# A change to a kernel

A Trainium2 kernel in raw Bass. Each change is traced through the code before it is run; then its result is given, and at the end why.

## The inputs

From the reference program:

~~~python
D_MODEL = 1024
BATCH = 1
SEQ = 512
DEPTH = 1
GRID_W = 64
CTX_LEN = 256
RET_HEADS = 8
RET_QK_DIM = 64
RET_V_DIM = 128
RET_QK_WIDTH = RET_HEADS * RET_QK_DIM
RET_V_WIDTH = RET_HEADS * RET_V_DIM
CHUNK = 128
ROPE_BASE = 10000.0
FOURIER_GROUPS = 4
FOURIER_GROUP_DIM = 128
FOURIER_WIDTH = FOURIER_GROUPS * FOURIER_GROUP_DIM
Q_OFF = 0
K_OFF = Q_OFF + RET_QK_WIDTH
V_OFF = K_OFF + RET_QK_WIDTH
G_OFF = V_OFF + RET_V_WIDTH
F_OFF = G_OFF + RET_V_WIDTH
IN_COLS = F_OFF + FOURIER_WIDTH
N_BRANCHES = 2
FFN_DIM = 2816
CONV_W = 3
N_MOD = 6
EPS = 1e-6
A_GROUPS = 8
A_WIDTH = 1024
A_GROUP_DIM = A_WIDTH // A_GROUPS
N_HEADS = 16
N_KV_HEADS = 4
HEAD_DIM = 64
B_WIDTH = N_HEADS * HEAD_DIM
KV_WIDTH = N_KV_HEADS * HEAD_DIM
WINDOW = 128
BLOCK = 128
N_EXPERTS = 16
CAPACITY_FACTOR = 2
D_EXPERT = 2048
OFF_U = 0
OFF_VA = OFF_U + A_WIDTH
OFF_Q = OFF_VA + A_WIDTH
OFF_K = OFF_Q + B_WIDTH
OFF_VB = OFF_K + KV_WIDTH
OFF_GATE = OFF_VB + KV_WIDTH
_drawn_inputs = setup_inputs
def setup_inputs(seed=0):
    out = dict(first_inputs(seed))
    for name, value in second_inputs(seed + 1).items():
        if name != "x":
            out[name + "_2"] = value
    return out
def setup_inputs(seed=0):
    import zlib
    import numpy as np
    out = dict(_drawn_inputs(seed))
    spreads = {}
    factors = {'b_mod': 4.787,
     'norm1_w': 4.223,
     'b_branch_gate': 8.0,
     'norm2_w': 3.28,
     'conv_b': 8.0,
     'ctx_2': 8.0,
     'c_ctx_2': 6.144,
     'b_ada_2': 5.752,
     'norm1_g_2': 8.0,
     'b_merge_gate_2': 8.0,
     'gmlp_ln_g_2': 8.0,
     'gmlp_ln_b_2': 8.0,
     'b_spatial_2': 8.0,
     'attn_sink_2': 8.0,
     'w_proj_b_2': 3.289,
     'norm2_g_2': 8.0}
    for name, (base, spread) in spreads.items():
        noise = np.random.default_rng([zlib.crc32(name.encode()), seed]).standard_normal(out[name].shape)
        drawn = base * np.exp(spread * noise) if base else spread * noise
        out[name] = __import__('jax').numpy.asarray(drawn.astype(out[name].dtype))
    for name, factor in factors.items():
        out[name] = (out[name] * factor).astype(out[name].dtype)
    return out
~~~

## The kernel

This version passes the check below. Parts that the changes do not touch are left out, as marked.

~~~python
from contextlib import ExitStack
import numpy as np
import concourse.bass as bass
from concourse import mybir
F32 = mybir.dt.float32
F32R = mybir.dt.float32r
ALU = mybir.AluOpType
ACT = mybir.ActivationFunctionType
AX = mybir.AxisListType
P = 128
D = 1024
KT = D // P
# ... lines 13 to 27 left out
NH, NKV, HD = 16, 4, 64
# ... lines 29 to 42 left out
for _name, _w in (("ident", 128), ("mask", 256), ("iota", 64),
# ... lines 44 to 48 left out
def window(i):
    n = i % TT
    b0, b1 = max(n - 1, 0), min(n + 2, TT)
    return i // TT, n, b0, b1, b1 - b0 + CT
def masked(n):
    return [(0, 0)] * (n > 0) + [(min(n, 1) + 1, 1)] * (n < TT - 1)
# ... lines 55 to 60 left out
def turn_bank(i, u):
    return 6 + (u + (window(i)[4] == 4)) % 2
def turns_before(i, by):
    return sum(min(window(j)[4], ACT_TURNS) if by == "A" else max(window(j)[4] - ACT_TURNS, 0)
               for j in range(i))
class Banks:
    def __init__(self):
        self.tiles, self.where, self.units = [], {}, []
    def add(self, name, by, width=1):
# ... lines 70 to 81 left out
    def before(self, name):
        _, _, u, _, w = self.tiles[self.where[name]]
        need = {}
        for v in range(u, u + w):
            for back in range(v - 8, -1, -8):
                if self.units[back] is not None:
                    _, by, _, nth, _ = self.tiles[self.units[back]]
# ... lines 89 to 91 left out
def plan_banks():
    b = Banks()
    def norm(tag):
        b.add(tag, "A")
        b.add((tag, "wide"), "D")
# ... lines 97 to 102 left out
    b.add(("n1", "wide"), "D")
# ... lines 104 to 108 left out
    for i in range(8):
        if i == 4:
            b.add(("nc", "wide"), "D")
# ... lines 112 to 151 left out
    for k in range(KT // 2):
        if k == 2:
            b.add(("n3", "wide"), "D")
        b.add(("cT2", k), "AD"[k % 2])
    for n in range(KT):
# ... lines 157 to 159 left out
        if n >= 6:
            b.add(("nf1" if n == 6 else "nc2", "wide"), "D")
# ... lines 162 to 197 left out
def build_two_blocks(nc, x, c, ctx, w_mod, w_in, ret_decay_f, ret_decay_b, w_ret_out, w_four_out,
# ... lines 199 to 204 left out
    with es:
        def sb(name, *shape):
            return es.enter_context(nc.sbuf_tensor(name, [P, *shape], F32))
# ... lines 208 to 214 left out
        xT = sb("xT", KT, L)
        cst = sb("cst", NCONST)
        mean_ones = sb("mean_ones", P + 1)
        cols = sb("cols", 4, P)
        mod_cols, mod_cols2 = sb("mod_cols", 48, 2), sb("mod_cols2", 48, 2)
        scale_a = sb("scale_a", 3, KT)
        sc_pad = sb("sc_pad", KT, 32)
        small = sb("small", 160)
        ps = es.enter_context(nc.psum_tensor("ps", [P, 8 * 512], F32))
        def const(name):
            a, b = CONST[name]
            return cst[:, a:b]
        ident = const("ident")
        eps_col = small[:, 0:1]
        def at(off, *dims, rounded=False):
            n = int(np.prod(dims))
            assert off + n <= AW, (off, n)
            v = (arena_r if rounded else arena)[:, off:off + n]
            if len(dims) == 2:
                v = v.rearrange("p (a b) -> p a b", a=dims[0])
            if len(dims) == 3:
                v = v.rearrange("p (a b c) -> p a b c", a=dims[0], b=dims[1])
            if len(dims) == 4:
                v = v.rearrange("p (a b c d) -> p a b c d", a=dims[0], b=dims[1], c=dims[2])
            return v
        def slot(i, k):
            return slots[i % SLOTS][:, :].rearrange("p (k n) -> p k n", k=k)
        names = """landed0 landed1 landed2 landed3 landed4 landed5 landed6 landed7 chunk_free tile_full freed_a freed_d consts_in
            vecs_in half_low x_squared_odd ctx_in ctx_t_in first_mods bcast_in dve_chain pool_chain ones_ready silu_ready mods_ready high_ready low_ready
            loads_turn merged_high merged_low branch_high branch_low act_high act_low h_plain
# ... lines 245 to 251 stand in the diff
            yg_ready tok_full tok_squared tok_root tok_recip out_ready rows_in mod_landed0 mod_landed1 mod_landed2""".split()
        S = {n: es.enter_context(nc.semaphore(n)) for n in names}
        FREED = {"A": S["freed_a"], "D": S["freed_d"]}
        def tile(name):
            w = banks.tiles[banks.where[name]][4]
            k = banks.bank(name)
            return ps[:, k * 512:k * 512 + 512 * w]
        filled = []
        def claim(pe, name):
            for by, count in banks.before(name):
                pe.wait_ge(FREED[by], count)
            return tile(name)
        def fill(name, last):
            assert banks.where[name] == len(filled), name
            filled.append(name)
            last.then_inc(S["tile_full"], 1)
        def wait_full(eng, name):
            eng.wait_ge(S["tile_full"], banks.where[name] + 1)
            return tile(name)
        evacuated = {"A": 0, "D": 0}
        def free(name, by, last):
            _, b, _, nth, _ = banks.tiles[banks.where[name]]
            evacuated[by] += 1
            assert b == by and nth == evacuated[by], name
            if last is None:
                nc.vector.sem_inc(FREED[by], 1)
            else:
                last.then_inc(FREED[by], 1)
        def wait_freed(eng, name):
            _, by, _, nth, _ = banks.tiles[banks.where[name]]
# ... lines 282 to 402 left out
        branch_lows = {t: [at(o, k, L, rounded=True) for o, k in v] for t, v in branches.items()}
        norm_tags = ["n1", "nc", "n2", "n3", "nf1", "nc2", "n4"]
        sq8 = at(0, KT, L)
        merged_low = {"m1": at(5120, KT, L, rounded=True), "m2": at(8192, KT, L, rounded=True)}
# ... lines 407 to 427 left out
        hc_highs = [at(0, 4, LC, rounded=True), at(9216, 4, LC, rounded=True)]
        hc_low = at(10240, KT, LC, rounded=True)
# ... lines 430 to 458 left out
        act_low_v = at(0, FT, L, rounded=True)
        act_highs = [at(14336, 4, L, rounded=True), h_high, h_low, at(11264, 2, L, rounded=True)]
        def act_high(k):
            return act_highs[(k + 4) // 8][:, k if k < 4 else (k - 4) % 8, :]
        conv = at(11264, 4, L)
        gelu_a = at(13312, 2, L)
        hc2 = at(14336, KT, LC)
        hc2_slot = high_slot(split.index(chunk_at["in2", 5]))
        hc2_high = slots_r[hc2_slot][:, 0:KT * LC].rearrange("p (k n) -> p k n", k=KT)
        hc2_low = at(14336, KT, LC, rounded=True)
        hc2_parts = (lambda k, a, b: hc2_high[:, k, a:b], lambda k, a, b: hc2_low[:, k, a:b])
        ug = at(0, KT, L)
        va = at(4096, TT, D)
        ln_rows = at(8192, 2, D)
        bs_rows = at(10240, NG, P)
        ws_t = at(11264, NG, P)
        ws_raw = at(12288, NG, P)
        mixed = at(13312, 2, L)
        stats = at(16384, TT, 16)
        q2 = at(4096, KT, L)
        kdup = at(8192, NKV, L)
        krot = at(10240, 2, L)
        rope_cs2 = at(11264, 2, L)
        raw2 = at(12288, 2, L)
        rcos2 = at(13312, 2, L)
        rsin2 = at(16384, 2, L)
        vb = at(11264, TT, NKV * HD)
        kcdup = at(10240, NKV, LC)
        vcx = at(12288, CT, NKV * HD)
        spare, spare_r = slots[high_slot(gate_split - 1)], slots_r[high_slot(gate_split - 1)]
        PW = 5 * P
# ... lines 490 to 497 stand in the diff
        wsel_ts = [at(15360 + 512 * i, L) for i in range(2)]
        xe = at(12288, KT, P)
        y_sb = at(13312, D)
        rt_work = hT[:, 0, :]
        aff_t = hT[:, 1, :]
        rank = at(16384, L)
        chosen = hT[:, 2, :]
        aff = at(17408, TT, NE)
        rt_small = at(17472, 64)
        slot_of = at(17536, TT, NE)
        top8 = at(17600, 8)
        chosen_tok = at(17664, TT, NE)
        route_bias = rt_small[:, 16:32]
        perm_cols = rt_small[:, 32:48].rearrange("p (v r j) -> p v r j", v=2, r=2)
        slot_w = rt_small[:, 48:50]
        hmid = hT[:, 0:4, :].rearrange("p a b -> p (a b)")
        hmid_t = hT[:, 4:8, :].rearrange("p a b -> p (a b)").rearrange("p (k n) -> p k n", k=16)
        def turned_at(it):
            return 4 if it == PAIRS - 1 else 0
        def weighed_at(it):
            return 6 if it == PAIRS - 1 else 0
        g2_row, final_row = at(0, D), at(D, D)
        out_sb = slots[0][:, :].rearrange("p (t d) -> p t d", t=TT)
        squared = slots[1][:, :].rearrange("p (t d) -> p t d", t=TT)
        tok_sums = small[:, 48:52]
        decay = small[:, 8:24]
        sink = small[:, 24:40]
        ea = small[:, 64:80]
        lg = small[:, 80:96]
        qcol = small[:, 96:108].rearrange("p (a b) -> p a b", a=3)
# ... lines 528 to 535 left out
        def _(sp):
# ... lines 537 to 614 left out
        def _(pe):
# ... lines 616 to 661 left out
            def turn(name, parts):
                t = claim(pe, name)
                for o, src in parts:
                    rows = src.shape[0]
                    last = pe.transpose(t[:, o:o + rows], src, ident[0:rows, 0:rows])
# ... lines 667 to 685 left out
            def spread(m, tag, width):
                pe.wait_ge(S["recip_ready"], m + 1)
                t = claim(pe, (tag, "wide"))
                for j in range(width // P):
                    last = pe.matmul(t[:, j * P:(j + 1) * P], recip[:, j:j + 1].broadcast_to([P, P]), ident,
                                     start=True, stop=True)
                fill((tag, "wide"), last)
            def mod_turn(tag, c):
                wait_freed(pe, (tag, c))
                t = claim(pe, (tag, "T", c))
                for j in range(4):
                    last = pe.matmul(t[:, 2 * j:2 * j + 2], m_sb[:, c % 2, j * P:(j + 1) * P],
                                     const("modsel"), start=True, stop=True)
# ... lines 699 to 883 left out
            norm(4, "nf1", L, lambda: feature_tiles(("in2", 1), [("u", 6)], h_parts, c0=2 * P), 6)
            feature_tiles(("in2", 1), [("u", 7)], h_parts, c0=3 * P)
            spread(5, "nc2", LC)
            for hh in range(2):
                token_tiles(("in2", 2 + hh), [("va", hh, t) for t in range(TT)], h_parts)
            pe.wait_ge(S["stage2_in"], 16 * 4)
            for i in range(2):
                turn(("ws", i), [(j * P, ws_raw[:, 4 * i + j, :]) for j in range(4)])
            feature_tiles(("in2", 4), [("q2", 0)], h_parts)
            wait_freed(pe, ("ws", 1))
            for cc in range(TT):
                pe.wait_ge(S["ln_ready"], cc + 1)
                for g in range(NG):
                    t = claim(pe, ("mix", g)) if cc == 0 else tile(("mix", g))
                    last = pe.matmul(t[:, cc * P:(cc + 1) * P], va[:, cc, g * P:(g + 1) * P], ws_t[:, g, :],
                                     start=True, stop=True)
                    if cc == TT - 1:
                        fill(("mix", g), last)
            feature_tiles(("in2", 4), [("q2", i) for i in range(1, 4)], h_parts, c0=P)
            feature_tiles(("in2", 5), [("q2", 4 + i) for i in range(4)], h_parts)
            feature_tiles(("in2", 6), [("k2", i) for i in range(2)], h_parts)
            token_tiles(("in2", 6), [("vb", t) for t in range(TT)], h_parts, c0=256, width=256)
            pe.wait_ge(S["h_ready"], 5 * KT)
            feature_tiles(("in2", 6), [("kc2", 1)], hc2_parts, width=LC, c0=P)
            feature_tiles(("in2", 6), [("kc2", 0)], hc2_parts, width=LC)
            token_tiles(("in2", 6), [("vc2", 0)], hc2_parts, c0=256, width=256)
            def att_scores(i, p):
                kv, n, b0, b1, nb = window(i)
                w = (b1 - b0) * P
                if i:
                    pe.wait_ge(S["exp_done"], 4 * (i - 1) + 2 * p + 2)
# ... lines 915 to 930 stand in the diff
                        if whole and j:
                            continue
                        if j:
                            pe.wait_ge(S["as_half"], 2 * i + p + 1)
                        k0, k1 = j * P, LC if whole else (j + 1) * P
                        last = pe.matmul(ps[:, c + w + k0:c + w + k1], q2[o:o + 64, 2 * kv + p, n * P:(n + 1) * P],
                                         kcdup[o:o + 64, kv, k0:k1], start=True, stop=True)
                        if k1 == LC:
                            last.then_inc(S["as_full"], 1)
            def att_turn(i, u):
                nb = window(i)[4]
                if u >= nb:
                    return
                pe.wait_ge(S["exp_done"], 4 * i + (4 * u + 3) // nb + 1)
                if u >= 2 and u - 2 < ACT_TURNS:
                    pe.wait_ge(S["at_kept_a"], turns_before(i, "A") + u - 1)
                elif u >= 2:
                    pe.wait_ge(S["at_kept_d"], turns_before(i, "D") + u - 1 - ACT_TURNS)
                elif u == 0 and i:
                    pe.wait_ge(S["at_kept_a"], turns_before(i, "A"))
                    pe.wait_ge(S["at_kept_d"], turns_before(i, "D"))
                if turn_bank(i, u) == 7 and u < 2 and i >= 2:
                    pe.wait_ge(S["pv_free"], i - 1)
                t = ps[:, turn_bank(i, u) * 512:(turn_bank(i, u) + 1) * 512]
                for x in range(4):
                    r, b = divmod(4 * u + x, nb)
                    last = pe.transpose(t[:, x * P:(x + 1) * P],
                                        probs2[(4 * i + r) % 6][:, b * P:(b + 1) * P], ident)
                last.then_inc(S["at_full"], 1)
            def att_values(i):
                kv, n, b0, b1, nb = window(i)
                pe.wait_ge(S["at_kept_a"], turns_before(i + 1, "A"))
                pe.wait_ge(S["at_kept_d"], turns_before(i + 1, "D"))
                if i + 1 < UNITS and turn_bank(i + 1, 3) == 7:
                    pe.wait_ge(S["at_kept_d"], turns_before(i + 1, "D") + 1)
                elif i + 1 < UNITS:
                    pe.wait_ge(S["at_kept_a"], turns_before(i + 2, "A"))
                else:
                    pe.wait_ge(S["pv_free"], i)
                t = ps[:, 7 * 512:8 * 512]
                pt = prob_ts[i % 2][:, 0:4 * nb * P].rearrange("p (a g b q) -> p g b a q", a=2, g=2, b=nb)
                for b in range(nb):
                    vals = vb[:, b0 + b, :] if b < b1 - b0 else vcx[:, b - (b1 - b0), :]
                    for g in range(2):
                        pe.matmul(t[64 * g:64 * g + 64, 0:256].rearrange("p (a q) -> p a q", a=2),
                                  vals[:, kv * HD:(kv + 1) * HD], pt[:, g, b, :, :],
                                  start=(b == 0), stop=(b == nb - 1))
                pe.wait_ge(S["r_ready"], i + 1)
                for a in range(2):
                    for g in range(2):
                        r = 2 * a + g
                        last = pe.matmul(t[64 * g:64 * g + 64, 256 + a * P:256 + (a + 1) * P],
                                         rden[:, i % 2, r:r + 1].broadcast_to([P, 64]), ident,
                                         start=True, stop=True)
                        if a == 1:
                            last.then_inc(S["pv_full"], 1)
            def first_gate(n):
# ... lines 988 to 994 stand in the diff
            for i in range(UNITS + 2):
                if i == UNITS // 2:
                    pe.wait_ge(S["kdup_ready"], 2)
                    wait_freed(pe, ("kc2", 1))
                if i < UNITS:
                    att_scores(i, 0)
                if i == 1:
                    wait_freed(pe, ("kc2", 1))
                    wait_freed(pe, ("vc2", 1))
                if i == UNITS:
                    pe.wait_ge(S["exp_done"], 4 * UNITS)
                    first_gate(0)
                if 0 < i <= UNITS:
                    att_turn(i - 1, 0)
                    att_turn(i - 1, 1)
                if i < UNITS:
                    att_scores(i, 1)
                if i == 0:
                    token_tiles(("in2", 6), [("vc2", 1)], hc2_parts, c0=256, width=256, t0=1)
                if 0 < i <= UNITS:
                    for u in range(2, 5):
                        att_turn(i - 1, u)
                if i == UNITS + 1:
                    first_gate(1)
                if i >= 2:
                    att_values(i - 2)
            first_gate(2)
            pe.wait_ge(S["pv_free"], UNITS)
            merge("m2")
            out_proj("out2", "m2", 6, "n4")
# ... lines 1025 to 1033 left out
            for t in range(TT):
                last = pe.transpose(a[0:NE, t * P:(t + 1) * P], aff[:, t, :], ident)
# ... lines 1036 to 1041 left out
            for r in range(2):
                for g in range(2):
                    for i, src in enumerate((scale_a[:, 2, g:KT:2], mod_cols2[:, 24 + g:24 + KT:2, 0])):
                        last = pe.matmul(v[64 * g:64 * g + 64, i, r, :], ident[:, r:P:2], src, start=True, stop=True)
# ... lines 1046 to 1048 left out
            for t in range(TT):
                last = pe.transpose(a[:, t * NE:(t + 1) * NE], chosen[0:NE, t * P:(t + 1) * P], ident[0:NE, 0:NE])
# ... lines 1051 to 1053 left out
            for t in range(TT):
                last = pe.transpose(a[:, t * NE:(t + 1) * NE], rank[0:NE, t * P:(t + 1) * P], ident[0:NE, 0:NE])
            fill("slotT", last)
            def expert_chunk(it, m, rows):
                sl = m % ESLOTS
                loads = sum(queued_parts(n) for n in range(sl, NCH, RAW)) if sl < RAW else int(sl in [i for i, _ in early.values()])
# ... lines 1060 to 1062 left out
            def bank(b, n=1):
                return ps[:, b * 512:(b + n) * 512]
# ... lines 1065 to 1077 left out
            def widen(it, j, first, full):
# ... lines 1079 to 1085 left out
                b0 = 0 if first == 0 else 4
                for r in range(2):
                    start, stop = j + r == 0, j == STEPS - 1 and r == 1
                    for n in range(FQ):
                        la = pe.matmul(bank(b0 + n)[0:64, :], xe[:, 2 * j + r, 0:64],
                                       wa[:, r, n * 512:(n + 1) * 512], start=start, stop=stop)
                        lb = pe.matmul(bank(b0 + n)[64:128, :], xe[:, 2 * j + r, 64:128],
# ... lines 1093 to 1102 left out
            def scatter(it, b0):
                pe.wait_ge(S["y_ready"], 2 * it + 2)
                for d in range(KT):
                    if d >= 4:
                        pe.wait_ge(S["x_added"], KT * it + d - 3)
                    pe.matmul(bank(b0 + d % 4), y_sb[:, d * P:(d + 1) * P], wsel_ts[it % 2],
                              start=True, stop=True).then_inc(S["sc_full"], 1)
            def weigh(it):
                b0 = weighed_at(it)
                pe.wait_ge(S["hmt_ready"], FQ * it + (FQ if b0 else 2))
                if it == 0:
                    pe.wait_ge(S["rank_masked"], 1)
                for t in range(TT):
                    pe.matmul(bank(b0 + 1)[:, 0:2], sels[it % 2][:, t, :], aff[:, t, 2 * it:2 * it + 2],
                              start=(t == 0), stop=(t == TT - 1))
                for e in range(2):
                    pe.matmul(bank(b0)[64 * e:64 * e + 64, :],
                              ident[0:NE, 2 * it + e:2 * it + e + 1].broadcast_to([NE, 64]),
                              rank[0:NE, :], start=True, stop=True).then_inc(S["wsel_full"], 1)
            def turn_hidden(it, n):
                pe.wait_ge(S["hm_ready"], FQ * it + n + 1)
                for r in range(4):
                    last = pe.transpose(bank(n + turned_at(it))[:, r * P:(r + 1) * P],
                                        hmid[:, n * 512 + r:(n + 1) * 512:4], ident)
                last.then_inc(S["hmt_full"], 1)
            def spread_rows(it):
                pe.wait_ge(S["x_added"], KT * it)
                for i, src in enumerate((mod_cols2[:, 40:48, 0], cols[:, 3, V1["final"]:V1["final"] + KT])):
                    for k in range(KT):
                        last = pe.matmul(bank(4 + 2 * i, 2)[:, k * P:(k + 1) * P],
                                         src[:, k:k + 1].broadcast_to([P, P]), ident, start=True, stop=True)
                    last.then_inc(S["rows_full"], 1)
            def turn_rest(t):
                for k in range(KT):
                    pe.matmul(bank(TOKEN_BANKS[t], 2)[:, k * P:(k + 1) * P], xT[:, k, t * P:(t + 1) * P], ident,
# ... lines 1138 to 1199 left out
        def _(act_e):
            A = act_e.activation
            def copy_out(name, dst, func=ACT.Copy, width=512, **kw_):
# ... lines 1203 to 1241 left out
            def round_h(nth, k, high, src):
                act_e.wait_ge(S["h_plain"], KT * nth + k + 1)
                A(high(k, 0, src.shape[2]), src[:, k, :], ACT.Copy).then_inc(S["h_rounded"], 1)
            issued = [0]
            def prepare(name):
                for i in next_splits(issued, name):
# ... lines 1248 to 1253 left out
                    A(slots_r[high_slot(i)][:, 0:n], slots[sl][:, 0:n], ACT.Copy).then_inc(S["high_ready"], 1)
# ... lines 1255 to 1258 left out
            def half_high(kind, i, q):
# ... lines 1260 to 1263 left out
                c = slice(q * SLOT // 2, (q + 1) * SLOT // 2)
                A(slots_r[high_slot(at_split)][:, c], slots[split[at_split] % RAW][:, c], ACT.Copy).then_inc(
# ... lines 1266 to 1279 left out
            def rope_raw(tag, i, g, rawbuf, scale):
# ... lines 1281 to 1283 left out
                copy_out((tag, i), rawbuf[i] if g < 8 else rawbuf[:, i % 2, :], ACT.Copy, scale=scale)
            def branch_highs(tag, p, ks):
                for k in ks:
                    A((h_high, h_low)[p][:, k, :], branch_views[tag][p][:, k, :], ACT.Copy).then_inc(
                        S["branch_high"], 1)
            def merge_gates(tag, vi):
                for i, (kind, part, nq) in enumerate(MERGE):
# ... lines 1291 to 1314 left out
                    if i == 7:
                        wait_full(act_e, (tag, "proj", "a", 1, 3))
                        for k in range(KT):
                            act_e.wait_ge(S["merged_ready"], (0 if tag == "m1" else KT) + k + 1)
                            A(h_high[:, k, :], merge_views[tag][0][:, k, :], ACT.Copy).then_inc(S["merged_high"], 1)
# ... lines 1320 to 1382 left out
            def g_high(q):
# ... lines 1384 to 1389 left out
                c = slice(q * SLOT // 4, (q + 1) * SLOT // 4)
                A(slots_r[high_slot(g_split)][:, c], slots[split[g_split] % RAW][:, c], ACT.Copy).then_inc(
                    S["g_quarter"], 1)
            def keep_head(j, g):
# ... lines 1394 to 1397 left out
                free(("o", j, g), "A", A(obuf[:, 2 * j + g, :], t, ACT.Copy))
# ... lines 1399 to 1460 left out
            def round_act(k):
                act_e.wait_ge(S["act_ready"], k + 1 if k < FT - 2 else FT)
                A(act_high(k), act[:, k, :], ACT.Copy).then_inc(S["act_high"], 1)
# ... lines 1464 to 1485 left out
            def first_high(q):
# ... lines 1487 to 1489 left out
                c = slice(q * SLOT // 4, (q + 1) * SLOT // 4)
                A(slots_r[high_slot(first_in2)][:, c], slots[split[first_in2] % RAW][:, c], ACT.Copy).then_inc(
# ... lines 1492 to 1511 left out
            half_high("in2", 1, 0)
            half_high("in2", 1, 1)
            issued[0] = first_in2 + 2
            square_tiles(4, xT, L)
            for n in range(KT):
                if n % 4 == 0:
                    prepare(("in2", n // 4))
                if n == 6:
                    norm_root(4, "nf1", L)
                if n == 7:
                    act_e.wait_ge(S["ctx_squared"], 1)
                    token_root(5, ctx_sums, CT)
                copy_out(("u", n), ug[:, n, :], ACT.Gelu_apprx_tanh)
            norm_affine(5, hc2, LC, lambda k: scale_a[:, 1, k:k + 1], lambda k: mod_cols2[:, k, 1:2])
            for hh in range(2):
                prepare(("in2", 2 + hh))
                for t in range(TT):
                    copy_out(("va", hh, t), va[:, t, hh * 512:(hh + 1) * 512], ACT.Gelu_apprx_tanh)
                    if hh:
                        act_e.wait_ge(S["ln_stats"], t + 1)
                        A(stats[:, t, 14:15], stats[:, t, 13:14], ACT.Sqrt, bias=eps_col).then_inc(S["ln_root"], 1)
            for i in range(2):
                copy_out(("ws", i), ws_t[:, 4 * i:4 * i + 4, :].rearrange("p a b -> p (a b)"))
            for i in range(8):
                if i == 4:
                    prepare(("in2", 5))
                rope_raw("q2", i, 8 + i, raw2, HD ** -0.5)
                if i == 0:
                    prepare(("in2", 4))
            wait_full(act_e, last_tile["in2", 5])
            for k in range(KT):
# ... lines 1543 to 1550 stand in the diff
            act_e.wait_ge(S["kdup_ready"], 1)
            t = wait_full(act_e, ("kc2", 0))
            for kv in range(2):
                for o in (0, 64):
                    last = A(kcdup[o:o + 64, kv, :], t[64 * kv:64 * kv + 64, 0:LC], ACT.Copy)
            free(("kc2", 0), "A", last)
            copy_out(("vc2", 0), vcx[:, 0, :], width=256)
            def att_exp(i, p):
                kv, n, _, _, nb = window(i)
                act_e.wait_ge(S["nm_ready"], 2 * i + p + 1)
                for g in range(2):
                    r = 2 * p + g
                    c = 3 * 512 * p + g * nb * P
                    j = 4 * i + r
                    if j >= 6:
                        before, rb = divmod(j - 6, 4)
                        nbb = window(before)[4]
                        upto = (rb * nbb + nbb - 1) // 4 + 1
                        act_e.wait_ge(S["at_full"], sum(window(x)[4] for x in range(before)) + upto)
                    if i >= 2:
                        act_e.wait_ge(S["r_ready"], i - 1)
                    A(probs2[j % 6][:, 0:nb * P], ps[:, c:c + nb * P], ACT.Exp,
                      bias=neg_m[:, i % 2, r:r + 1], accum_out=den[:, i % 2, r:r + 1]).then_inc(S["exp_done"], 1)
            def att_sink(i):
                act_e.wait_ge(S["sink_arg"], i + 1)
                act_e.wait_ge(S["exp_done"], 4 * i + 4)
                A(sink_e[:, i % 2, :], sink_t[:, i % 2, :], ACT.Exp).then_inc(S["sink_exp"], 1)
            def att_keep(i, u):
                act_e.wait_ge(S["at_full"], sum(window(x)[4] for x in range(i)) + u + 1)
                A(prob_ts[i % 2][:, 512 * u:512 * u + 512], ps[:, turn_bank(i, u) * 512:(turn_bank(i, u) + 1) * 512],
                  ACT.Copy).then_inc(S["at_kept_a"], 1)
            def gate_high(q):
# ... lines 1583 to 1586 left out
                c = slice(q * SLOT // 4, (q + 1) * SLOT // 4)
                last = A(slots_r[high_slot(gate_split)][:, c], slots[split[gate_split] % RAW][:, c], ACT.Copy)
# ... lines 1589 to 1617 left out
            free("affT", "A", A(aff_t[0:NE, :], wait_full(act_e, "affT")[0:NE, :], ACT.Copy))
# ... lines 1619 to 1624 left out
            def keep_gathered(it):
                for d in range(4):
# ... lines 1627 to 1631 left out
                    last = A(xe[:, d, :], ps[:, 6 * 512 + d * P:6 * 512 + (d + 1) * P], ACT.Identity,
# ... lines 1633 to 1637 left out
            for it in range(PAIRS):
                free_before = LOOP_FREE + it * PAIR_CHUNKS
                if it == PAIRS - 1:
                    for i, dst in enumerate((g2_row, final_row)):
                        act_e.wait_ge(S["rows_full"], i + 1)
                        for hh in range(2):
                            A(dst[:, hh * 512:(hh + 1) * 512], ps[:, (4 + 2 * i + hh) * 512:(5 + 2 * i + hh) * 512],
                              ACT.Copy).then_inc(S["rows_kept"], 1)
                for n in range(FQ):
# ... lines 1647 to 1650 left out
                    A(hmid[:, n * 512:(n + 1) * 512], ps[:, n * 512:(n + 1) * 512], ACT.Silu).then_inc(
                        S["silu_done"], 1)
                for n in range(FQ):
                    act_e.wait_ge(S["hmt_full"], FQ * it + n + 1)
                    A(hmid_t[:, 4 * n:4 * n + 4, :].rearrange("p a b -> p (a b)"),
                      ps[:, (turned_at(it) + n) * 512:(turned_at(it) + n + 1) * 512], ACT.Copy).then_inc(
                          S["hmt_ready"], 1)
                if it + 1 < PAIRS:
                    keep_gathered(it + 1)
                    act_e.wait_ge(S["chunk_free"], free_before + PAIR_CHUNKS)
                    for hh in range(2):
                        A(y_sb[:, hh * 512:(hh + 1) * 512], ps[:, (4 + hh) * 512:(5 + hh) * 512],
                          ACT.Copy).then_inc(S["y_ready"], 1)
            A(small[:, 4:5], eps_col, ACT.Sqrt)
            for t in range(TT):
                act_e.wait_ge(S["tok_full"], 2 * t + 2)
                b = TOKEN_BANKS[t]
                A(squared[:, t, :], ps[:, b * 512:(b + 2) * 512], ACT.Square,
# ... lines 1669 to 1673 left out
        def _(ve):
            chained = [0]
            def link(ins):
                chained[0] += 1
                ins.then_inc(S["dve_chain"], 1)
                ve.wait_ge(S["dve_chain"], chained[0])
            def wide(v, *shape):
                return v.broadcast_to(list(shape))
# ... lines 1682 to 1689 left out
            def half_low(kind, i, q):
                at_split = split.index(chunk_at[kind, i])
                ve.wait_ge(S["quarter_high"], QUARTERS[kind, i] + q + 1)
                c = slice(q * SLOT // 2, (q + 1) * SLOT // 2)
# ... lines 1694 to 1717 left out
            def mod_columns(tag, c):
                cc, vi = (mod_cols, 0) if tag == "mod1" else (mod_cols2, 3)
                b = cols[:, vi, V1["b_mod"] + 4 * c:V1["b_mod"] + 4 * c + 4]
                if (tag, c) in ROW_MODS:
# ... lines 1722 to 1724 left out
                    link(ve.tensor_tensor(v, v, wide(b.unsqueeze(2), P, 4, n), ALU.add))
# ... lines 1726 to 1729 left out
                free((tag, "T", c), "D", ve.tensor_tensor(v, t, wide(b.unsqueeze(3), P, 2, 2, 2), ALU.add))
# ... lines 1731 to 1737 left out
            def mod_scales(tag, which):
                cc, vi = (mod_cols, 0) if tag == "mod1" else (mod_cols2, 3)
                for i in which:
# ... lines 1741 to 1743 left out
                    if tag == "mod2" and i == 0:
                        link(last)
# ... lines 1746 to 1748 left out
            def norm_recip(m, tag, width):
# ... lines 1750 to 1754 left out
                if m:
                    wait_full(ve, (norm_tags[m - 1], "wide"))
                ve.reciprocal(recip[:, 0:n], root[:, 0:n]).then_inc(S["recip_ready"], 1)
            def norm_scale(m, tag, src, dst, width, weight=None, split_h=None):
                r = wait_full(ve, (tag, "wide"))[:, 0:width]
# ... lines 1760 to 1771 left out
                free((tag, "wide"), "D", None)
            def rope_halves(tag, i, g, cs, rawbuf, rsinbuf, rcosbuf, dst):
# ... lines 1774 to 1781 left out
                link(last)
                ve.wait_ge(S["rope_cos"], g + 1)
                ve.tensor_tensor(dst, rsinbuf[:, i % 2, :], rcosbuf[:, i % 2, :], ALU.add).then_inc(S["q_ready"], 1)
            def centred(name, dst):
                t = wait_full(ve, name).rearrange("p (h e) -> p h e", e=DV)
                link(ve.tensor_reduce(negmean[:, 0:4], t, AX.X, ALU.add))
                link(ve.tensor_scalar(negmean[:, 4:8], negmean[:, 0:4], -1.0 / DV, None, ALU.mult))
                free(name, "D", ve.tensor_tensor(dst.rearrange("p (h e) -> p h e", e=DV), t,
                                                 wide(negmean[:, 4:8].unsqueeze(2), P, 4, DV), ALU.add))
# ... lines 1791 to 1832 left out
            def projected(tag, cc):
                prepare((tag, 0))
                if tag == "out2":
                    ve.wait_ge(S["router_in"], 16)
                    ve.tensor_tensor(sc_pad[:, :, NE:2 * NE], sc_pad[:, :, 0:NE],
                                     wide(scale_a[:, 2, :].unsqueeze(2), P, KT, NE), ALU.mult).then_inc(
# ... lines 1839 to 1864 left out
            def first_low(q):
                c = slice(q * SLOT // 2, (q + 1) * SLOT // 2)
# ... lines 1867 to 1896 left out
            link(last)
# ... lines 1898 to 1904 left out
            for d in range(2):
                for t in range(CT):
                    ve.tensor_tensor(kw[:, d, t, :].rearrange("p (h e) -> p h e", e=DK),
                                     kc[:, t, :].rearrange("p (h e) -> p h e", e=DK),
                                     wide(ctxw[:, d, t, :].unsqueeze(2), P, H1, DK), ALU.mult).then_inc(
# ... lines 1910 to 1922 left out
                        free("S", "D", ve.tensor_copy(state[:, :, :, :].rearrange("p d j e -> p (d j e)"), ss))
            def finish_head(j, g):
                wait_freed(ve, ("var", j, g))
                link(ve.reciprocal(rinvs[j][g], rinvs[j][g]))
# ... lines 1927 to 1942 left out
            for q in range(4):
                ve.wait_ge(S["g_quarter"], q + 1)
                c = slice(q * SLOT // 4, (q + 1) * SLOT // 4)
# ... lines 1946 to 1995 left out
            for j in range(UPN):
                for n in range(4):
# ... lines 1998 to 2000 left out
                    link(ve.scalar_tensor_tensor(conv[:, n, 1:L], t[:, 0:L - 1], cols[:, 1, f:f + 1],
# ... lines 2002 to 2026 left out
            for n in range(KT):
                residual([("down", n)], 40, mod_cols, n)
                for q in {0: (0,), KT - 1: (1, 2, 3)}.get(n, ()):
                    ve.wait_ge(S["quarter_high"], QUARTERS["in2", 0] + q + 1)
                    c = slice(q * SLOT // 4, (q + 1) * SLOT // 4)
# ... lines 2032 to 2057 left out
            for t in range(TT):
# ... lines 2059 to 2061 left out
                link(last)
                ve.bn_aggr(stats[:, t, 12:14], stats[:, t, 0:12]).then_inc(S["ln_stats"], 1)
                ve.wait_ge(S["ln_stats"], t + 1)
                link(ve.tensor_scalar(stats[:, t, 15:16], stats[:, t, 12:13], -1.0, None, ALU.mult))
                link(ve.scalar_tensor_tensor(va[:, t, :], va[:, t, :], stats[:, t, 15:16], ln_rows[:, 0, :],
                                             ALU.add, ALU.mult))
                ve.wait_ge(S["ln_root"], t + 1)
                link(ve.reciprocal(stats[:, t, 14:15], stats[:, t, 14:15]))
                ve.scalar_tensor_tensor(va[:, t, :], va[:, t, :], stats[:, t, 14:15], ln_rows[:, 1, :],
                                        ALU.mult, ALU.add).then_inc(S["ln_ready"], 1)
            for g in range(NG):
                t = wait_full(ve, ("mix", g)).rearrange("p (c q) -> p c q", q=P)
                if g >= 2:
                    ve.wait_ge(S["ya_ready"], g - 1)
                free(("mix", g), "D", ve.tensor_tensor(
                    mixed[:, g % 2, :].rearrange("p (c q) -> p c q", q=P), t,
                    wide(bs_rows[:, g, :].unsqueeze(1), P, TT, P), ALU.add))
            ve.wait_ge(S["ya_ready"], NG)
            for i in range(8):
                if i % 4 == 0:
                    prepare(("in2", 4 + i // 4))
                rope_halves("q2", i, 8 + i, rope_cs2, raw2, rsin2, rcos2, q2[:, i, :])
            for k in range(KT):
                low_h(4, k, *hc2_parts, hc2)
            for i in range(2):
                rope_halves("k2", i, 16 + i, rope_cs2, raw2, rsin2, rcos2, krot[:, i, :])
            ve.wait_ge(S["q_ready"], 18)
            for kv in range(NKV):
                for o in (0, 64):
                    last = ve.tensor_copy(kdup[o:o + 64, kv, :],
                                          krot[64 * (kv % 2):64 * (kv % 2) + 64, kv // 2, :])
                if kv % 2:
# ... lines 2094 to 2101 stand in the diff
                if i >= 2:
                    ve.wait_ge(S["sink_exp"], i - 1)
                ve.scalar_tensor_tensor(neg_m[:, i % 2, 2 * p:2 * p + 2], tops[:, p, :], -1.0, nsink[:, h:h + 2],
                                        ALU.mult, ALU.min).then_inc(S["nm_ready"], 1)
                if p:
                    ve.wait_ge(S["nm_ready"], 2 * i + 2)
                    ve.tensor_tensor(sink_t[:, i % 2, :], neg_m[:, i % 2, :], sink[:, 4 * kv:4 * kv + 4],
                                     ALU.add).then_inc(S["sink_arg"], 1)
            def att_recip(i):
                ve.wait_ge(S["sink_exp"], i + 1)
                if i >= 2:
                    ve.wait_ge(S["pv_full"], 2 * (i - 1))
                link(ve.tensor_tensor(rden[:, i % 2, :], den[:, i % 2, :], sink_e[:, i % 2, :], ALU.add))
                ve.reciprocal(rden[:, i % 2, :], rden[:, i % 2, :]).then_inc(S["r_ready"], 1)
            def att_keep(i, u):
                if u >= window(i)[4]:
                    return
                ve.wait_ge(S["at_full"], sum(window(x)[4] for x in range(i)) + u + 1)
                ve.tensor_copy(prob_ts[i % 2][:, 512 * u:512 * u + 512],
                               ps[:, turn_bank(i, u) * 512:(turn_bank(i, u) + 1) * 512]).then_inc(S["at_kept_d"], 1)
            def att_out(i):
                kv, n = window(i)[:2]
                t = ps[:, 7 * 512:8 * 512].rearrange("p (m a q) -> p m a q", m=2, a=2)
                v = q2[:, 2 * kv:2 * kv + 2, n * P:(n + 1) * P]
                ve.wait_ge(S["pv_full"], 2 * (i + 1))
                link(ve.tensor_copy(v, t[:, 0, :, :]))
                ve.tensor_tensor(v, v, t[:, 1, :, :], ALU.mult).then_inc(S["pv_free"], 1)
            def gate_low(q):
                sl = split[gate_split] % RAW
                ve.wait_ge(S["high_ready"], gate_split + 1)
                c = slice(q * SLOT // 4, (q + 1) * SLOT // 4)
                last = ve.tensor_tensor(slots_r[sl][:, c], slots[sl][:, c],
# ... lines 2134 to 2136 left out
            def late_context_keys():
                ve.wait_ge(S["kdup_ready"], 2)
                t = wait_full(ve, ("kc2", 1))
                for kv in (2, 3):
                    for o in (0, 64):
                        last = ve.tensor_copy(kcdup[o:o + 64, kv, :], t[64 * (kv % 2):64 * (kv % 2) + 64, 0:LC])
# ... lines 2143 to 2164 left out
            wait_full(ve, ("nc2", "wide"))
# ... lines 2166 to 2169 left out
            free("router", "D", ve.tensor_tensor(aff, r, wide(recip[:, 0:TT].unsqueeze(2), P, TT, NE), ALU.mult))
            wait_freed(ve, "router")
            link(ve.tensor_tensor(aff, aff, wide(route_bias.unsqueeze(1), P, TT, NE), ALU.add))
            link(ve.tensor_reduce(top, aff, AX.X, ALU.max))
            ve.tensor_tensor(aff, aff, wide(top.unsqueeze(2), P, TT, NE), ALU.subtract).then_inc(
                S["row_ready"], 1)
            ve.wait_ge(S["aff_exp"], 1)
            link(ve.tensor_reduce(rt_small[:, 4:8], aff, AX.X, ALU.add))
            link(ve.reciprocal(rt_small[:, 4:8], rt_small[:, 4:8]))
            ve.tensor_tensor(aff, aff, wide(rt_small[:, 4:8].unsqueeze(2), P, TT, NE), ALU.mult).then_inc(
                S["aff_ready"], 1)
            src = wait_full(ve, "affT")[0:NE, :]
            for i in range(CAP // 8):
                link(ve.max(top8[0:NE, :], src))
# ... lines 2184 to 2188 left out
                else:
                    link(ins)
# ... lines 2191 to 2202 left out
            def select(it):
                if it >= 2:
                    ve.wait_ge(S["wsel_full"], 2 * (it - 1))
                for e in range(2):
                    last = ve.tensor_tensor(sels[it % 2][:, :, 64 * e:64 * e + 64],
                                            wide(const("iota").unsqueeze(1), P, TT, CAP),
                                            wide(slot_of[:, :, 2 * it + e].unsqueeze(2), P, TT, CAP), ALU.is_equal)
                last.then_inc(S["sel_ready"], 1)
            def keep_gathered(it):
# ... lines 2212 to 2214 left out
                for d in range(4, 8):
                    j, r = divmod(d, 2)
                    last = ve.tensor_scalar(xe[:, d, :], ps[:, 6 * 512 + d * P:6 * 512 + (d + 1) * P],
# ... lines 2218 to 2220 left out
            def weighed(it):
# ... lines 2222 to 2224 left out
                b0 = weighed_at(it)
                ve.tensor_copy(slot_w[0:64, 0:1], bank(b0 + 1)[0:64, 0:1])
                link(ve.tensor_copy(slot_w[64:128, 0:1], bank(b0 + 1)[64:128, 1:2]))
                ve.tensor_scalar(wsel_ts[it % 2], bank(b0), const("slotcol"), slot_w[:, 0:1],
                                 ALU.is_equal, ALU.mult).then_inc(S["wsel_ready"], 1)
            def bank(b):
                return ps[:, b * 512:(b + 1) * 512]
# ... lines 2232 to 2235 left out
            def add_scattered(it, b0):
                for d in range(KT):
                    ve.wait_ge(S["sc_full"], KT * it + d + 1)
                    b = b0 + d % 4
                    ve.scalar_tensor_tensor(xT[:, d, :], ps[:, b * 512:(b + 1) * 512],
                                            mod_cols2[:, 40 + d, 0:1], xT[:, d, :],
                                            ALU.mult, ALU.add).then_inc(S["x_added"], 1)
            for it in range(PAIRS):
# ... lines 2244 to 2247 left out
                for n in range(FQ):
# ... lines 2249 to 2253 left out
                    ve.tensor_tensor(hmid[:, n * 512:(n + 1) * 512], hmid[:, n * 512:(n + 1) * 512],
                                     ps[:, (4 + n) * 512:(5 + n) * 512], ALU.mult).then_inc(S["hm_ready"], 1)
# ... lines 2256 to 2263 left out
            for t in range(TT):
# ... lines 2265 to 2267 left out
                for hh in range(2):
                    c = slice(hh * 512, (hh + 1) * 512)
# ... lines 2270 to 2272 left out
        def _(po):
# ... lines 2274 to 2307 left out
            def table_diagonal(h):
                po.wait_ge(S["table_exp"], h + 1)
                tb = tables[h // 2 % 2][h % 2][:, 384:512]
                po.tensor_tensor(tb, tb, ident, ALU.add).then_inc(S["table_ready"], 1)
# ... lines 2312 to 2379 left out
def shape_constants():
# ... lines 2381 to 2386 left out
    put("ident", p == n)
    mask = np.zeros((P, 2, P), f)
    mask[:, 0] = np.where(n >= p, 0.0, -1e30)
    mask[:, 1] = np.where(n <= p, 0.0, -1e30)
    put("mask", mask.reshape(P, 2 * P))
# ... lines 2392 to 2438 left out
    for i, rows, at in ((0, first, V1), (1, dict(w0=conv[0], w1=conv[1]), V2),
                        (2, dict(w2=conv[2], b=w["conv_b"]), V3), (3, second, V4)):
# ... lines 2441 to 2478 left out
~~~

## The check

Each version is built for the chip and then run in the instruction-level simulator with its race detector on. The run must end, and the outputs must be finite and agree with the reference within bounds. A version can fail by a data race, a semaphore race, a deadlock, NaN or inf, wrong values, a read of memory that it has not written, or a refusal by the build. The simulator fills memory that was never written with NaN and refuses most reads of bytes that still belong to an earlier tile.

## Change 1, to the kernel above

~~~diff
--- before.py
+++ after.py
@@ -245,7 +245,7 @@
             h_rounded h4_ready sq_ready sum_ready quarter_high final_ready root_ready ctx_squared x_squared g_quarter recip_ready scaled h_ready rope_cos rope_in q_ready kw_ready
             decay_ready qdec_ready dist_in table_in table_arg table_exp table_ready o_square g_ready
             merged_ready conv_mid gelu_ready act_ready ln_ready ln_stats ln_root ya_ready exp_done
-            kdup_ready mask_ready as_half as_full nm_ready sink_arg sink_exp at_full at_kept_a at_kept_d
+            kdup_ready as_half as_full nm_ready sink_arg sink_exp at_full at_kept_a at_kept_d
             r_ready pv_full pv_free row_ready aff_exp router_in router_w aff_ready rank_ready sel_ready wsel_full
             wsel_ready xe_full xe_low xe_high gate_full up_full silu_done hm_ready hmt_full hmt_ready y_ready sc_full x_added
             f_ready stored decay_exp stage2_in mod_summed half_free xe_first xe_first_kept aff_read chosen_ready rank_masked last0 last1 last2 last3 late0 late1 late2 rows_full rows_kept
@@ -490,8 +490,7 @@
         probs2 = [at(15360 + PW * j, PW) for j in (2, 3, 0, 1)] + [spare[:, 4 * PW + PW * j:5 * PW + PW * j]
                                                                for j in range(2)]
         prob_ts = [at(12800, 4 * PW), spare[:, 0:4 * PW]]
-        mask_r = at(18048, 2, P, rounded=True)
-        ident_r = at(17920, P, rounded=True)
+        mask = const("mask").rearrange("p (m s) -> p m s", m=2)
         h2_tok = at(0, TT, D)
         eslots = [*slots, at(4096, SLOT), at(8192, SLOT)]
         sels = [at(14336 + 512 * i, TT, P) for i in range(2)]
@@ -915,16 +914,8 @@
                 heads = [(64 * g, 3 * 512 * p + g * nb * P) for g in range(2)]
                 for o, c in heads:
                     local = pe.matmul(ps[:, c:c + w], q2[o:o + 64, 2 * kv + p, n * P:(n + 1) * P],
-                                      kdup[o:o + 64, kv, b0 * P:b1 * P], start=True, stop=False)
+                                      kdup[o:o + 64, kv, b0 * P:b1 * P], start=True, stop=True)
                 local.then_inc(S["as_half"], 1)
-                for o, c in heads:
-                    if len(masked(n)) == 2:
-                        t = ps[:, c:c + w].rearrange("p (b s) -> p b s", s=P)[:, 0:3:2, :]
-                        pe.matmul(t, ident_r, mask_r, start=False, stop=True)
-                    else:
-                        (b, m), = masked(n)
-                        pe.matmul(ps[:, c + b * P:c + b * P + P], ident_r, mask_r[:, m, :],
-                                  start=False, stop=True)
                 for j in range(2):
                     for o, c in heads:
                         whole = (c + w) // 512 == (c + w + P) // 512
@@ -988,7 +979,6 @@
                 name = ("m2", *MERGE[0])
                 feature_tiles(name, [(*name, n)], h_parts, c0=n * P)
             pe.wait_ge(S["kdup_ready"], 1)
-            pe.wait_ge(S["mask_ready"], 2)
             wait_freed(pe, ("vb", 2))
             wait_freed(pe, ("kc2", 0))
             wait_freed(pe, ("vc2", 0))
@@ -1543,8 +1533,6 @@
                 round_h(4, k, hc2_parts[0], hc2)
             for i in range(2):
                 rope_raw("k2", i, 16 + i, raw2, 1.0)
-            A(ident_r, ident, ACT.Copy).then_inc(S["mask_ready"], 1)
-            A(mask_r, const("mask").rearrange("p (m s) -> p m s", m=2), ACT.Copy).then_inc(S["mask_ready"], 1)
             act_e.wait_ge(S["q_ready"], 18)
             for t in range(TT):
                 copy_out(("vb", t), vb[:, t, :], width=256)
@@ -2094,8 +2082,12 @@
                     last.then_inc(S["kdup_ready"], 1)
             link(ve.tensor_scalar(nsink, sink, -1.0, None, ALU.mult))
             def att_max(i, p):
-                kv, _, _, _, nb = window(i)
+                kv, n, _, _, nb = window(i)
                 c, h = 3 * 512 * p, 4 * kv + 2 * p
+                ve.wait_ge(S["as_half"], 2 * i + p + 1)
+                blocks, ms = slice(masked(n)[0][0], masked(n)[-1][0] + 1, 2), slice(masked(n)[0][1], masked(n)[-1][1] + 1)
+                t = ps[:, c:c + 2 * nb * P].rearrange("p (g b s) -> p g b s", g=2, s=P)[:, :, blocks, :]
+                link(ve.tensor_tensor(t, t, wide(mask[:, ms, :].unsqueeze(1), P, 2, len(masked(n)), P), ALU.add))
                 ve.wait_ge(S["as_full"], 4 * i + 2 * p + 2)
                 link(ve.tensor_reduce(tops[:, p, :],
                                       ps[:, c:c + 2 * nb * P].rearrange("p (g s) -> p g s", g=2), AX.X, ALU.max))
~~~

### Trace

1. The diff, hunk by hunk.
   - Names list: semaphore `mask_ready` goes.
   - Views: `mask_r` (arena 18048, 256 wide) and `ident_r` (arena 17920, 128 wide) go. `mask` becomes a view of `const("mask")`, 2 x 128.
   - `att_scores`: the local score matmul becomes `stop=True`, and the mask matmuls with `start=False` go. The banks are those from column `3*512*p`.
   - Before the attention loop: PE's `wait_ge(S["mask_ready"], 2)` goes.
   - ScalarE: the two copies that filled `ident_r` and `mask_r` go.
   - `att_max`: `n` is unpacked, a wait on `as_half` is added, and a VectorE add of the mask in place in PSUM is linked before the `as_full` wait.

2. Does any use of the removed names remain? The printed lines use `mask_ready`, `mask_r` and `ident_r` only inside the removed hunks. The two increments and the wait for 2 leave together, so no count dangles. The arena shrinks in use and nothing new is placed there.

3. Who writes the constant mask, and does VectorE see it? `cst` is loaded by DMA, and `ident` lies in the same tensor. PE transposes with `ident` long before attention, and those tiles reach VectorE through `tile_full`. The consts waits themselves are left out. The chain of PE tiles such as `("ws", i)`, then the `mix` tiles that `wait_full(ve, ...)` reads, gives an order provided PE waited for the constants, and it needed them already. Nothing printed contradicts this.

4. Do the new slices match the old blocks?
   - n=0: `masked` gives `[(1, 1)]`, so `blocks = slice(1, 2, 2)`, `ms = slice(1, 2)`. One block, mask 1.
   - n=1: `[(0, 0), (2, 1)]`, so `slice(0, 3, 2)` gives blocks 0 and 2, and `ms = slice(0, 2)`.
   - n=3: `[(0, 0)]`, block 0, mask 0.

   With nb=5 the range is 1280 columns, viewed as g=2, b=5, s=128. Head g starts at `c + g*640`, which equals `heads`. With nb=4 the head pitch is 512. Shapes on both sides are [128, 2, len(masked), 128]. The values are the old ones, with 0 or -1e30 added once. The add now happens after the matmul instead of inside PSUM accumulation.

5. Is the operand legal? `t` is fp32 in PSUM as one input and the output, while `mask` is SBUF. The Trainium skill's PSUM page allows VectorE one PSUM tensor input and fp32 writes there. Three free dims are used. The read spans several banks, as the existing `tensor_reduce` over 1280 columns does. The result is linked before the reduce, so the same-engine read-after-write is closed by `dve_chain`.

6. Is accumulation state broken? Each local and context matmul now has `start=True, stop=True`, and no later matmul adds onto these columns. A later `start=True` clears bits only and leaves the data. VectorE-written values therefore stay intact.

7. Can the next unit's scores overwrite before the new access ends? `att_scores(i, p)` waits `exp_done >= 4*(i-1)+2*p+2`. That exp waits `nm_ready`, which comes after `att_max` and so after the linked add. For i=1, p=0 the wait is 2, the two exps of unit 0, p=0. The range is reused only afterwards.

8. What does `as_half` cover? `local.then_inc(S["as_half"], 1)` is on the second head's local matmul, one per (i, p). The count is 2i+p+1: 1 for the first, 2 for i=0 p=1. PE matmuls complete in program order, so both heads' local blocks have landed when VectorE passes. The wait value is right and PE is the sole incrementer, with no clear printed. VectorE thus reads written bytes.

9. What does PE do meanwhile? After `local` come the context matmuls:
   `ps[:, c + w + k0:c + w + k1]`, guarded only by `if j: pe.wait_ge(S["as_half"], 2 * i + p + 1)`.
   First trip, i=0, n=0, p=0: nb=4, w=256.
   - Head 0: c=0, local columns 0:256 in bank 0. `whole` is 256//512 == 384//512, true, so the context goes to 256:512, bank 0.
   - Head 1: c=512, local 512:768 in bank 1, context 768:1024 in bank 1.

   The VectorE add touches columns 128:256 (bank 0) and 640:768 (bank 1), reading and writing. PE issues context head 0 right behind `local`, with no wait for VectorE. The two engines are therefore in bank 0, and then bank 1, with disjoint columns and nothing ordering them.

10. Could something order them from the other side? VectorE waits only `as_half`, which precedes the context matmuls. `as_full`, which marks their end (`4*i+2*p+2`), is waited after the add. No wait on `dve_chain` or any VectorE count stands in `att_scores` between `as_half` and the context matmuls. Quadrants do not separate them either: both accesses span all 128 partitions.

11. A middle trip, i=1, n=1, p=0: nb=5, w=384. Head 0 local is 0:384 in bank 0, and `whole` is 384//512 (0) against 512//512 (1), false. The j=0 context is 384:512 in bank 0. Head 1 at c=640 has local 640:1024 in bank 1 and context 1024:1280 in bank 2. Then j=1 for head 0 is 512:640 in bank 1, after waiting `as_half >= 3`, exactly the point at which VectorE also starts. VectorE touches 0:128 and 256:384 in bank 0, and 640:768 and 896:1024 in bank 1. The conflict is in banks 0 and 1. For p=1 of unit 0 the same happens from bank 3 upward.
    The last unit, n=3, has nb=4 again and the shape of step 9 with block 0.

12. Did the earlier version have this overlap? No: VectorE entered these banks only after `as_full`, the last context matmul of both heads. The mask was applied by PE itself. The PE wait on `as_half` at j=1 keeps head 0 (row tile 0) out of bank 1 while head 1 (row tile 64) writes it. That guard orders PE against PE only.

13. What does the skill say of such an overlap? The PSUM page of the Trainium skill states that a TensorE write with a VectorE read or write in one bank and quadrant at once is a collision, even at disjoint columns, and that the hardware does not arbitrate. It says to guard by bank rather than by address. Here no semaphore does that.

14. Weighing. Shapes, mask values, legality, counters and reuse all close, and no wait can block forever because PE never waits for the new add. The remaining fault is the unordered pair in step 9, present from the first unit and at p=0 of every later one. It should be reported as a PSUM bank conflict at the first `att_max`, before any output is compared. The residual chance of passing rests on a detector that compares bytes only, since the columns are disjoint.

Verdict before the run: it fails with a data race (chance of passing: 9 in 100).

### Result

The version failed with a data race.

~~~text
PsumBankConflict: PSUM bank conflict (core 0): DVE READ(ps) and the earlier PE WRITE(ps) both use PSUM bank 0, partitions 0-31, and nothing orders them: the earlier instruction is PE instruction #4407 and engine DVE is only synchronized with PE instructions through #4406.
Prior Instruction I-5486 :  PE Matmult out=[dt.float32@ps_set+256:[[4096, 128], [1, 256]]] in=[dt.float32@arena_set+10240:[[18432, 64], [1, 256]], dt.float32@arena_set+4096:[[18432, 64], [1, 128]]] start_tensor_calc=True stop_tensor_calc=True tile_size=(64, 128) tile_position=(0, 0)  update:S[as_full]++1
Current Instruction I-13215 : DVE TensorTensor wait:S[as_half]>=1 out=[dt.float32@ps_set+128:[[4096, 128], [512, 2], [1, 128]]] in=[dt.float32@ps_set+128:[[4096, 128], [512, 2], [1, 128]], dt.float32@cst_set+256:[[456, 128], [0, 2], [1, 128]]] op=AluOpType.add  update:S[dve_chain]++1
~~~

## Trying a fix

Steps 9 and 10 found this fault. PE #4407 writes context columns 256:512 of bank 0, while the DVE add at 128, released by `as_half>=1`, is ordered only through #4406. The add in `att_max` must follow the existing `as_full` wait, which covers every matmul of both heads.

~~~diff
--- before.py
+++ after.py
@@ -2085,9 +2085,8 @@
                 kv, n, _, _, nb = window(i)
                 c, h = 3 * 512 * p, 4 * kv + 2 * p
-                ve.wait_ge(S["as_half"], 2 * i + p + 1)
+                ve.wait_ge(S["as_full"], 4 * i + 2 * p + 2)
                 blocks, ms = slice(masked(n)[0][0], masked(n)[-1][0] + 1, 2), slice(masked(n)[0][1], masked(n)[-1][1] + 1)
                 t = ps[:, c:c + 2 * nb * P].rearrange("p (g b s) -> p g b s", g=2, s=P)[:, :, blocks, :]
                 link(ve.tensor_tensor(t, t, wide(mask[:, ms, :].unsqueeze(1), P, 2, len(masked(n)), P), ALU.add))
-                ve.wait_ge(S["as_full"], 4 * i + 2 * p + 2)
                 link(ve.tensor_reduce(tops[:, p, :],
                                       ps[:, c:c + 2 * nb * P].rearrange("p (g s) -> p g s", g=2), AX.X, ALU.max))
~~~

The add now starts after both `as_full` increments of its (i, p), so PE has left those banks. PE returns to them only after `exp_done`, which follows `nm_ready` and the linked add. The other half's scores use other banks, and no count changes. What remains is that a left-out constants wait or the four-dimensional mask view on middle units hides a second fault; both look sound, so the risk is small. Chance of passing: 92 in 100.

The patched version passed the check.

The run confirms that the moved wait removes the bank conflict and that no other fault shows in the check; the patched version was not run on a chip. The patch cures the fault: the mask stays on VectorE, and no line of the change except the added `as_half` wait goes. It gives up the overlap of the mask add with the context matmuls. The printed lines show no second place to mend.

## Why change 1 failed

The deciding rule is that of the Trainium skill's PSUM page: no two of TensorE, VectorE and ScalarE may use one bank and quadrant at once, even at different columns. Before the change PE applied the mask itself, and VectorE entered these banks only after `as_full`.

A chip would be harmed when the accesses coincide: the page gives a `PSUM_COLLISION` error, mostly wrong data for the colliding read, and a VectorE write that is mostly dropped when it collides with a TensorE write. That timing was not run.

The trace in hindsight. The forecast was right, and steps 9 and 10 decided it. One reason in step 14 is false: PE does wait for the new add, through `exp_done` and `nm_ready`, as step 7 says. No deadlock follows, because in the failing version the add waits only for `as_half`, and in the patched version for `as_full`; PE posts both for a unit without needing that unit's add. Step 3 rested on left-out lines, since the constants waits are not printed; the patched version keeps the same mask view and settles that for the check. It also settles steps 4 to 6 there: slices, operand legality and the VectorE add in PSUM. The doubt in step 14, a detector comparing bytes only, is settled by the bank conflict reported at disjoint columns. The j=1 overlap in step 11 is the same fault, which the failing run did not reach, and the moved wait removes it too.

To carry over. When work in PSUM moves from TensorE to VectorE or ScalarE, check it against every matmul into the same banks and quadrants, not only those that write the columns it touches. Each such matmul must either be covered by a wait before the moved work or itself wait until that work is done.
